# A change to a kernel

A Trainium2 kernel in raw Bass. Each change is traced through the code before it is run; then its result is given, and at the end why.

## The inputs

From the reference program:

~~~python
D_MODEL = 1024
BATCH = 1
SEQ = 512
DEPTH = 2
GRID_W = 64
CHUNK = 128
EPS = 1e-6
MIX_WIDTH = D_MODEL
RET_HEADS = 8
RET_DH = (MIX_WIDTH // 2) // RET_HEADS
RET_WIDTH = RET_HEADS * RET_DH
ROPE_BASE = 10000.0
NA_HEADS = 8
NA_DH = (MIX_WIDTH // 2) // NA_HEADS
NA_WIDTH = NA_HEADS * NA_DH
NA_WIN_R = 8
NA_WIN_C = 16
NA_QBLK = 16
AB_IN_DIM = 4 * RET_WIDTH + 3 * NA_WIDTH
SSD_INNER = 2 * D_MODEL
SSD_HEADDIM = 64
SSD_HEADS = SSD_INNER // SSD_HEADDIM
SSD_GROUPS = 4
SSD_HPG = SSD_HEADS // SSD_GROUPS
SSD_STATE = 128
SSD_CONV = 5
SSD_XBC = SSD_INNER + 2 * SSD_GROUPS * SSD_STATE
SSD_IN_DIM = SSD_INNER + SSD_XBC + 2 * SSD_HEADS
FFN_DIM = 2816
FFN_CONV = 3
N_EVEN = (DEPTH + 1) // 2
N_ODD = DEPTH // 2
CHUNK_2 = 64
N_MIXERS = 4
N_A = len(range(0, DEPTH, N_MIXERS))
N_B = len(range(1, DEPTH, N_MIXERS))
N_C = len(range(2, DEPTH, N_MIXERS))
N_D = len(range(3, DEPTH, N_MIXERS))
Q_BLOCK = 128
MLA_HEADS = 16
MLA_NOPE = 64
MLA_ROPE = 32
MLA_V = 64
def setup_inputs(seed=0):
    out = dict(first_inputs(seed))
    for name, value in second_inputs(seed + 1).items():
        if name != "x":
            out[name + "_2"] = value
    return out
def setup_inputs(seed=0):
    import zlib
    import numpy as np
    out = dict(_drawn_inputs(seed))
    spreads = {}
    factors = {'c_conv_b': 2.952,
     'norm_mix_2': 6.07,
     'norm_ffn_2': 3.682,
     'mla_q_norm_2': 8.0,
     'mla_kv_norm_2': 8.0,
     'mla_q_gain_2': 8.0,
     'mla_k_gain_2': 8.0,
     'mlstm_head_norm_2': 8.0}
    for name, (base, spread) in spreads.items():
        noise = np.random.default_rng([zlib.crc32(name.encode()), seed]).standard_normal(out[name].shape)
        drawn = base * np.exp(spread * noise) if base else spread * noise
        out[name] = __import__('jax').numpy.asarray(drawn.astype(out[name].dtype))
    for name, factor in factors.items():
        out[name] = (out[name] * factor).astype(out[name].dtype)
    return out
~~~

## The kernel

This version passes the check below. Parts that the changes do not touch are left out, as marked.

~~~python
import math
from contextlib import ExitStack
import numpy as np
import concourse.bass as bass
from concourse import mybir
F32 = mybir.dt.float32
F32R = mybir.dt.float32r
ALU = mybir.AluOpType
ACT = mybir.ActivationFunctionType
AX = mybir.AxisListType
P = 128
SEQ = 512
DM = 1024
KT = DM // P
NT = SEQ // P
EPS = 1e-6
HD = 64
BLOCK = 8 * P
RET_HEADS = 8
NA_HEADS = 8
GRID_W = 64
ROWS = SEQ // GRID_W
WIN_R, WIN_C, QBLK = 8, 16, 16
SPAN = QBLK + WIN_C
FFN_TILES = 2816 // P
SSD_HEADS, SSD_GROUPS = 32, 4
MLA_HEADS, MLA_QK, MLA_NOPE, MLA_ROPE = 16, 96, 64, 32
Q_RANK, KV_RANK = 384, 256
ML_HEADS = 4
GATE_CAP = 15.0
# ... lines 31 to 37 stand in the diff
NEG = -1e30
STREAM = [("ab_in", 28), ("ab_out", 8), ("up0", 44), ("down0", 22), ("c_in", 41), ("c_out", 16),
          ("up1", 44), ("down1", 22), ("mla_d", 6), ("mla_q", 6), ("mla_kv", 4),
          ("mla_o", 8), ("mlp_up0", 32), ("mlp_down0", 32), ("ml_in", 25), ("ml_out", 8),
          ("mlp_up1", 32), ("mlp_down1", 32)]
FIRST = {}
_at = 0
for _name, _n in STREAM:
    FIRST[_name] = _at
    _at += _n
NBLOCKS = _at
COLS = [("mix_pre", 16), ("mix_post", 16), ("ffn_pre", 16), ("ffn_post", 16), ("mix2", 16), ("ffn2", 16),
        ("gn_g", 4), ("lgam", 16), ("cw", 5 * 24), ("cb", 24), ("dskip", 16), ("cnorm", 16),
        ("fw", 2 * 3 * 44), ("fb", 2 * 44), ("qn", 3), ("kvn", 2), ("qgn", 1), ("qgr", 1), ("kgr", 1), ("kgn", 1), ("even32", 1), ("odd32", 1),
        ("bif", 1), ("hnorm", 8), ("dtb", 1), ("alog", 1)]
COL = {}
_at = 0
for _name, _n in COLS:
    COL[_name] = _at
    _at += _n
NCOLS = _at
TABLES = {"base": [("ident", P), ("ones", P)],
          "ab": [("blk64", P), ("centre", P), ("cos", SEQ), ("sin", SEQ), ("dist", WIDE - 1), ("namask", 3 * 256)],
          "step": [("stepF", WIDE), ("stepB", WIDE)],
          "mla": [("mmask", SEQ), ("mcos", SEQ), ("msin", SEQ), ("mrot", P), ("half", P)]}
TABLE_WORDS = {k: sum(n for _, n in v) for k, v in TABLES.items()}
RPB_READ = 48 * 15
def shape_tables():
# ... lines 66 to 68 left out
    def rotation(half, width, first):
        m = np.zeros((P, width), f)
        for c in range(width):
            if c % (2 * half) < half:
                m[first + c + half, c] = -1.0
            else:
                m[first + c - half, c] = 1.0
        return m
    def angles(half, base_row, rows):
        inv = (f(1.0) / (f(10000.0) ** (np.arange(half, dtype=f) / f(half)))).astype(f)
# ... lines 79 to 81 left out
        for r in range(rows):
            c[base_row + r], s[base_row + r] = cos[r % half], sin[r % half]
# ... lines 84 to 96 left out
    t = {"ident": np.eye(P), "ones": np.ones((P, P)),
# ... lines 98 to 102 left out
         "half": p // HD == np.arange(P)[None, :] // HD}
    return {k: np.concatenate([t[n].astype(f) for n, _ in v], 1) for k, v in TABLES.items()}
class At:
# ... lines 106 to 109 left out
    def half(self):
# ... lines 111 to 125 left out
def build(nc, A, stop=None):
    with ExitStack() as ctx:
        sems = {}
        def sem(name):
            if name not in sems:
                sems[name] = ctx.enter_context(nc.semaphore(name))
            return sems[name]
# ... lines 133 to 160 left out
        quarter_lo, _ = place("quarter_lo", 7 * QUARTER, F32R, at=arena_at + MLP_TILES * SEQ + 4 * 2 * QUARTER)
        odd_lo, _ = place("odd_lo", QUARTER, F32R, at=sq_at + QUARTER)
        tok_hi, _ = place("tok_hi", 4 * 2 * QUARTER, F32R, at=arena_at + MLP_TILES * SEQ)
        tok_lo, _ = place("tok_lo", 4 * 2 * QUARTER, F32R, at=m_at)
        ident, ones = base_t[:, 0:P], base_t[:, P:2 * P]
        bank = [ctx.enter_context(nc.psum_tensor(f"bank{i}", [P, SEQ], F32)) for i in range(8)]
# ... lines 167 to 209 left out
        def extra(b):
            return 5 * PAIRS * sum(b >= FIRST[f"mlp_down{f}"] for f in range(2))
# ... lines 212 to 216 left out
        def sp_stream(sp):
# ... lines 218 to 220 left out
            for i in map(At, range(4, 32)):
                sp.wait_ge(sem("w_used"), i.value(1, -3))
# ... lines 223 to 225 left out
            for lo, hi in ((32, rows), (rows, Z0 + 5), (Z0 + 5, Z0 + 18), (Z0 + 18, first_pair(0) + 2)):
# ... lines 227 to 231 left out
                for i in tiles(sp, lo, hi) if lo != Z0 + 5 else map(At, range(lo, hi)):
                    sp.wait_ge(sem("w_used"), i.value(1, -3))
# ... lines 234 to 236 left out
            for f in range(2):
                sp_pairs(sp, f)
                rest = FIRST[f"mlp_down{f}"] + 4
                for i in tiles(sp, rest, NBLOCKS if f else first_pair(1) + 2):
                    sp.wait_ge(sem("w_used"), i.value(1, extra(rest) - 3))
# ... lines 242 to 269 left out
        def dve_split_quarter(dve, i, q):
            at = i % 4 * BLOCK + q * 2 * P
            dve.wait_ge(sem("w_hi"), i + 1)
            ins = dve.tensor_tensor(wlo[:, at:at + 2 * P], wraw[:, at:at + 2 * P], whi[:, at:at + 2 * P], ALU.subtract)
            if q == 3:
                ins.then_inc(sem("w_lo"), 1)
        def dve_split(dve, i):
            if i.base >= NBLOCKS:
                return
            slot = i.base % 4
            dve.wait_ge(sem("w_hi"), i.value(1, 1 + extra(i.base)))
            dve.tensor_tensor(low_home(i), wraw[:, slot * BLOCK:(slot + 1) * BLOCK],
                              whi[:, slot * BLOCK:(slot + 1) * BLOCK], ALU.subtract).then_inc(sem("w_lo"), 1)
        def dve_split_half(dve, i, part):
            at = i.base % 4 * BLOCK + part * (BLOCK // 2)
            dve.wait_ge(sem("w_hi"), i.base + 1)
            ins = dve.tensor_tensor(wlo[:, at:at + BLOCK // 2], wraw[:, at:at + BLOCK // 2], whi[:, at:at + BLOCK // 2],
                                    ALU.subtract)
            if part:
                ins.then_inc(sem("w_lo"), 1)
        def low_home(i):
# ... lines 291 to 297 stand in the diff
            at = (i.base % 4) * BLOCK + c
            return whi[:, at:at + n], low_home(i)[:, c:c + n]
        def three(pe, out, w, a, start, stop):
            (wh, wl), (ah, al) = w, a
            pe.matmul(out, wh, ah, start=start, stop=False)
            pe.matmul(out, wh, al, start=False, stop=False)
            return pe.matmul(out, wl, ah, start=False, stop=stop)
        def hn_parts(k):
            return hnhi[:, k * SEQ:(k + 1) * SEQ], hnlo[:, k * SEQ:(k + 1) * SEQ]
        def act_exp_ln(act):
            act.preload_act_table_set("natural_log_exp_and_others")
        UP_OF = ["ab_in", "up0", "c_in", "up1", "mla_d", "mlp_up0", "ml_in", "mlp_up1"]
        NORM_G = [("mix_pre", 0), ("ffn_pre", 0), ("mix_pre", 8), ("ffn_pre", 8),
                  ("mix2", 0), ("ffn2", 0), ("mix2", 8), ("ffn2", 8)]
        POSTED = (1, 2, 3, 4)
        def act_rsqrt(act, src, dst, scale, eps, done, lo=0, hi=P, power=-0.5):
            act_order(act, act.activation(dst, src, ACT.Ln, bias=const(eps, lo, hi), scale=scale))
            act.activation(dst, dst, ACT.Exp, scale=power).then_inc(sem(done), 1)
        X_PIECES = (0, 2, 4)
        def act_norm(act, n):
            g, g0 = NORM_G[n]
            for m in range(KT):
                if n == 0:
                    if m == 0:
                        act.wait_ge(sem("x_loaded0"), 32)
                    elif m in X_PIECES:
                        act.wait_ge(sem(f"x_loaded{X_PIECES.index(m)}"), 16)
# ... lines 325 to 412 left out
        def pe_up(pe, name, norm, segments, between=None):
# ... lines 414 to 419 left out
            for lo, hi, read, more in segments:
                for m in tiles(pe, max(lo, first), hi):
                    i = m + b0
                    pe.wait_ge(sem("w_lo"), i.value(1, 1 + extra(b0)))
# ... lines 424 to 429 left out
                    mm.then_inc(sem("w_used"), 1)
                    if between and m.r is None:
                        between(pe, m.base)
        def pe_up_first(pe, b0, norm, lags):
            def weights(b):
                pe.wait_ge(sem("w_lo"), b0 + b + 1 + extra(b0))
            for s in range(KT + max(lags[-1], 1)):
                for b, lag in enumerate(lags):
                    if lag:
                        continue
                    if s < KT:
# ... lines 441 to 444 left out
                        (wh, wl), high = w_parts(At(b0 + b), s * P), hn_parts(s)[0]
                        pe.matmul(bank[b][:, :], wh, high, start=s == 0, stop=False)
                        pe.matmul(bank[b][:, :], wl, high, start=False, stop=False)
                for b, lag in enumerate(lags):
# ... lines 449 to 462 left out
                    if k == KT - 1:
                        mm.then_inc(sem("w_used"), 1)
        def wait_up(eng, name, m):
            eng.wait_ge(sem("w_used"), m.value(1, FIRST[name] + 1 + extra(FIRST[name])))
        def act_high(act, name, k):
            src, ready, _ = MIXERS[name]
            ready(act, k)
            if k.base >= 2:
                act.wait_ge(sem("w_used"), k.value(1, FIRST[name] - 1 + extra(FIRST[name])))
# ... lines 472 to 477 left out
        def split_at(name, K, k):
            return k.r is not None or {"c_out": 2, "ml_out": 1}.get(name, 0) <= k.base < K - 1
# ... lines 480 to 487 left out
        def dve_down(dve, name, K, begun):
            b0 = FIRST[name]
            for lo, hi in ((0, 4), (4, K - 2), (K - 2, K)):
                for k in tiles(dve, lo, hi):
                    if lo or k.base >= begun:
                        dve_low_part(dve, name, k)
                    if name == "c_out" and (k.r is not None or k.base < K - 2):
# ... lines 495 to 497 left out
                    if name == "ml_out" and k.r is None and k.base in (1, 3):
                        dve_ml_gate(dve, 2 + k.base // 3)
        def pe_down(pe, name, K, d, free):
# ... lines 501 to 507 left out
            for lo, hi in ((2, last),) if name in FIRST_ROWS else ((0, 1), (1, last)):
                for k in tiles(pe, lo, hi):
                    pe.wait_ge(sem("a_lo"), k.value(1, A0[name] + 1))
                    pe.wait_ge(sem("w_lo"), k.value(1, b0 + 1 + extra(b0)))
# ... lines 512 to 515 left out
                    mm.then_inc(sem("w_used"), 1)
            skew = K - 1 - last
            for s in range(KT + 2 * skew):
                if s in (0, 2 * skew):
                    k = last + (s > 0)
                    pe.wait_ge(sem("a_lo"), A0[name] + k + 1)
                    pe.wait_ge(sem("w_lo"), b0 + k + 1 + extra(b0))
                if skew and s < KT:
                    mm = part(At(K - 2), s)
                    if s == KT - 1:
                        mm.then_inc(sem("w_used"), 1)
                if s >= 2 * skew:
                    m = s - 2 * skew
                    part(At(K - 1), m).then_inc(sem("down_done" if m < KT - 1 else "w_used"), 1)
            if d < 4:
                pe_post(pe, d)
        def pe_down_first(pe, name):
            for k, lo, hi in FIRST_ROWS[name]:
                if name == "c_out" and (k, lo) == (1, 2):
                    pe_ssd_total(pe, 3)
                if name == "ml_out" and (k, lo) == (1, 0):
                    pe_ml_total(pe, 3)
                pe_row(pe, name, k, lo, hi)
        def pe_row(pe, name, k, lo, hi):
            if lo == 0:
                pe.wait_ge(sem("a_lo"), A0[name] + k + 1)
                pe.wait_ge(sem("w_lo"), FIRST[name] + k + 1 + extra(FIRST[name]))
# ... lines 543 to 546 left out
            if hi == KT:
                mm.then_inc(sem("w_used"), 1)
# ... lines 549 to 552 left out
        def wait_down(eng, name, K, d, m):
            if m < KT - 1:
                eng.wait_ge(sem("down_done"), 7 * d + m + 1)
            else:
                eng.wait_ge(sem("w_used"), FIRST[name] + K + extra(FIRST[name]))
# ... lines 558 to 635 left out
        D_OF = {"ab_out": (0, 8), "down0": (1, 22), "c_out": (2, 16), "down1": (3, 22),
                "mla_o": (4, 8), "mlp_down0": (5, 32), "ml_out": (6, 8), "mlp_down1": (7, 32)}
# ... lines 638 to 648 left out
        def act_ffn_up(act, f):
            b0 = FIRST[f"up{f}"]
            for lo, hi in ((0, 4), (4, 40), (40, 44)):
                for m in tiles(act, lo, hi):
# ... lines 653 to 658 left out
                    if m.base >= 4:
                        act.wait_ge(sem("ffn_hidden"), m.half().value(1, 22 * f - 1))
# ... lines 661 to 665 left out
        def dve_ffn_up(dve, f):
            b0 = FIRST[f"up{f}"]
            for lo, hi in ((0, 4), (4, 40), (40, 44)):
                for m in tiles(dve, lo, hi):
# ... lines 670 to 679 left out
                        dve_next(dve, f"up{f}", m)
                    c, u = cbuf(m), ubuf(m)
                    dve.wait_ge(sem("ffn_center"), m.value(1, 44 * f + 1))
                    dve.scalar_tensor_tensor(out=c[:, 1:SEQ], in0=u[:, 0:SEQ - 1], scalar=col("fw", m + 132 * f),
                                             in1=c[:, 1:SEQ], op0=ALU.mult, op1=ALU.add).then_inc(sem("ffn_left"), 1)
                    dve.wait_ge(sem("ffn_left"), m.value(1, 44 * f + 1))
                    dve.scalar_tensor_tensor(out=c[:, 0:SEQ - 1], in0=u[:, 1:SEQ], scalar=col("fw", m + (132 * f + 88)),
                                             in1=c[:, 0:SEQ - 1], op0=ALU.mult, op1=ALU.add).then_inc(sem("ffn_conv"), 1)
                    if m.base % 2 == 1:
                        p = m.half()
                        dve.wait_ge(sem("ffn_conv"), m.value(1, 44 * f + 1))
                        dve.wait_ge(sem("ffn_gelu"), p.value(1, 22 * f + 1))
                        dve.tensor_tensor(tile(p), cbuf(m + -1), c, ALU.mult).then_inc(sem("ffn_hidden"), 1)
        def pe_ffn_up(pe, f, norm):
            pe_up(pe, f"up{f}", norm, [(2, 4, None, 0), (4, 44, "ffn_u", 44 * f - 3)])
        def pair_counts(order):
            return {q: i + 1 for i, q in enumerate(order)}
        def before(*steps):
            return [(q, n) for q, n in steps if 0 <= n < PAIRS]
# ... lines 699 to 707 stand in the diff
            return first_pair(f) + extra(first_pair(f)) + USED[q, n]
        def split(f, q, n):
            return first_pair(f) + extra(first_pair(f)) + SPLIT[q, n]
        def plain_used(f, m):
            return FIRST[f"mlp_up{f}"] + extra(first_pair(f)) + m + 1
        def relu_done(f, m):
            return 32 * f + m + 1
        POOL_SUMS, COPIES, DVE_SUMS = 1 + 4 * PAIRS + MLP_TILES, 5 + 2 * PAIRS, 7 + 2 * PAIRS
        TOKEN_SUMS = ("t3", "t1", "t2", "t4")
        SUM_AT = {"s1": 0, "s2": 1, "s3": 2, "s4": 3}
        def pool_summed(f, q, n):
            return POOL_SUMS * f + 1 + 4 * n + SUM_AT[q] + 1
        def hidden_scaled(f, m):
            return POOL_SUMS * f + 1 + 4 * PAIRS + m + 1
        def z_copied(f, n):
            return COPIES * f + 5 + 2 * n + 1
# ... lines 724 to 734 stand in the diff
            a = TOKEN_AT[t] * 2 * QUARTER
            return slice(a, a + 2 * QUARTER) if k is None else slice(a + k * HALF_N, a + (k + 1) * HALF_N)
        def sum_raw(q):
            return over_a[:, SUM_AT[q] * SEQ:(SUM_AT[q] + 1) * SEQ]
        def block_raw(f, n, q):
            i = first_pair(f) + 2 * n + (q in ("a21", "a22"))
            a = i % 4 * BLOCK + (q in ("a12", "a22")) * QUARTER
            return wraw[:, a:a + QUARTER]
        def wait_block(eng, f, n, second):
# ... lines 744 to 751 stand in the diff
            if q == "a22" and n % 2:
                return odd_lo[:, :]
            a = ("a11", "s1", "a12", "s2", "s3", "s4", "a22").index(q) * QUARTER
            return quarter_lo[:, a:a + QUARTER]
        def pair_bank(n, c):
            return bank[3 * (n % 2) + "xwz".index(c)][:, 0:HALF_N]
        def pair_tile(n, second, half):
            return tile(PLAIN + 2 * n + second)[:, half * HALF_N:(half + 1) * HALF_N]
        def w_copy(n):
            return sq[:, n % 2 * HALF_N:(n % 2 + 1) * HALF_N]
        def sp_pairs(sp, f):
            for i in (first_pair(f) + 2, first_pair(f) + 3):
                sp.wait_ge(sem("w_lo"), i - 3 + extra(i))
# ... lines 765 to 771 stand in the diff
            pool.wait_ge(sem("sum_copied"), COPIES * f + 1)
            pool.wait_ge(sem("norm_added"), 6 + 2 * f)
            b = over_a[:, :].rearrange("p (k s) -> p k s", k=4)
            pool.tensor_tensor(mT[:, token("t1")].rearrange("p (k s) -> p k s", k=4), b[:, :, HALF_N:SEQ], b[:, :, 0:HALF_N],
                               ALU.subtract).then_inc(sem("sum_pool"), 1)
            pool.wait_ge(sem("sum_pool"), POOL_SUMS * f + 1)
            pool.wait_ge(sem("sum_dve"), DVE_SUMS * f + 1)
            for n in range(PAIRS):
                wait_block(pool, f, n, 0)
                wait_block(pool, f, n, 1)
                if n:
                    pool.wait_ge(sem("w_lo"), split(f, "s1", n - 1))
                pool.tensor_tensor(sum_raw("s1"), block_raw(f, n, "a21"), block_raw(f, n, "a22"), ALU.add)\
                    .then_inc(sem("sum_pool"), 1)
                if n:
                    pool.wait_ge(sem("w_lo"), split(f, "s2", n - 1))
                pool.wait_ge(sem("sum_pool"), pool_summed(f, "s1", n))
                pool.tensor_tensor(sum_raw("s2"), sum_raw("s1"), block_raw(f, n, "a11"), ALU.subtract)\
                    .then_inc(sem("sum_pool"), 1)
                if n:
                    pool.wait_ge(sem("w_lo"), split(f, "s3", n - 1))
                pool.tensor_tensor(sum_raw("s3"), block_raw(f, n, "a11"), block_raw(f, n, "a21"), ALU.subtract)\
                    .then_inc(sem("sum_pool"), 1)
                if n:
                    pool.wait_ge(sem("w_lo"), split(f, "s4", n - 1))
                pool.wait_ge(sem("sum_pool"), pool_summed(f, "s2", n))
                pool.tensor_tensor(sum_raw("s4"), block_raw(f, n, "a12"), sum_raw("s2"), ALU.subtract)\
                    .then_inc(sem("sum_pool"), 1)
            pool.wait_ge(sem("norm_rstd"), 6 + 2 * f)
            for m in range(MLP_TILES):
                pool.wait_ge(sem("mlp_hidden"), relu_done(f, m))
                pool.tensor_tensor(tile(m), tile(m), rstd[:, :], ALU.mult).then_inc(sem("sum_pool"), 1)
        def act_mlp_up(act, f):
            name, norm = f"mlp_up{f}", 5 + 2 * f
            g, g0 = NORM_G[norm]
            def hidden_square(m):
                act.wait_ge(sem("mlp_relu"), relu_done(f, m))
                act.activation(tile(m), tile(m), ACT.Square).then_inc(sem("mlp_hidden"), 1)
            def token_high(t):
                if t == "t1":
                    act.wait_ge(sem("sum_pool"), POOL_SUMS * f + 1)
                else:
                    act.wait_ge(sem("sum_dve"), DVE_SUMS * f + {"t3": 1, "t2": 2, "t4": 3}[t])
# ... lines 815 to 821 stand in the diff
                    act.wait_ge(sem("sum_pool"), pool_summed(f, q, n))
                    src = sum_raw(q)
                else:
                    wait_block(act, f, n, q == "a22")
                    src = block_raw(f, n, q)
                act.activation(quarter_hi(f, q, n), src, ACT.Copy).then_inc(sem("w_hi"), 1)
# ... lines 828 to 834 stand in the diff
            def relu_c(n):
                act.wait_ge(sem("sum_dve"), c_summed(f, n))
                act.activation(pair_tile(n, 1, 1), pair_tile(n, 1, 1), ACT.Relu)
            def relu_w(n):
                act.wait_ge(sem("w_used"), used(f, "s4", n))
                act.activation(pair_tile(n, 0, 1), pair_bank(n, "w"), ACT.Relu).then_inc(sem("mlp_relu"), 1)
            def relu_x(n):
                act.wait_ge(sem("w_used"), used(f, "a12", n))
                act.activation(pair_tile(n, 0, 0), pair_bank(n, "x"), ACT.Relu)
            def relu_z(n):
                act.wait_ge(sem("w_used"), used(f, "a22", n))
                act.activation(pair_tile(n, 1, 0), pair_bank(n, "z"), ACT.Relu).then_inc(sem("mlp_relu"), 1)
            def copy_w(n):
                act.wait_ge(sem("w_used"), used(f, "s1", n))
                if n >= 2:
                    act.wait_ge(sem("sum_dve"), c_summed(f, n - 2))
                act.activation(w_copy(n), pair_bank(n, "w"), ACT.Copy).then_inc(sem("sum_copied"), 1)
            for m in range(PLAIN):
                if m == 0:
                    for j in range(KT):
                        act_square(act, j)
                    act_split(act, At(FIRST[name] + 3))
                    for j in range(4):
# ... lines 858 to 889 stand in the diff
                if n:
                    relu_w(n - 1)
                    hidden_square(PLAIN + 2 * (n - 1))
                relu_x(n)
                if n + 1 < PAIRS:
                    high("a12", n + 1)
                else:
                    act_split(act, At(FIRST[f"mlp_down{f}"]))
                if n:
                    relu_z(n - 1)
                if n + 1 < PAIRS:
                    high("a22", n + 1)
                if n:
                    hidden_square(PLAIN + 2 * (n - 1) + 1)
            act.wait_ge(sem("w_lo"), split(f, "s4", PAIRS - 1))
            act_high(act, f"mlp_down{f}", At(0))
            act_high(act, f"mlp_down{f}", At(1))
            act.wait_ge(sem("w_used"), used(f, "s2", PAIRS - 1))
            act_split(act, At(FIRST[f"mlp_down{f}"] + 1))
            relu_c(PAIRS - 1)
            relu_w(PAIRS - 1)
            hidden_square(MLP_TILES - 2)
            relu_z(PAIRS - 1)
            hidden_square(MLP_TILES - 1)
            act.wait_ge(sem("w_used"), used(f, "a22", PAIRS - 1))
        def dve_mlp_up(dve, f):
            name, norm = f"mlp_up{f}", 5 + 2 * f
            g, g0 = NORM_G[norm]
            def tokens(t):
                half = slice(0, HALF_N) if t == "t4" else slice(HALF_N, SEQ)
                if t == "t3":
                    dve.wait_ge(sem("sum_copied"), COPIES * f + 1)
                if t == "t2":
                    dve.wait_ge(sem("sum_pool"), POOL_SUMS * f + 1)
                if t == "t4":
                    dve.wait_ge(sem("sum_dve"), DVE_SUMS * f + 2)
                    dve.wait_ge(sem("norm_sum"), norm + 1)
                for j in range(4):
                    less = over_a[:, j * SEQ + HALF_N:(j + 1) * SEQ] if t == "t3" else mT[:, token("t1" if t == "t2" else "t2", j)]
                    ins = dve.scalar_tensor_tensor(out=mT[:, token(t, j)], in0=xt(4 + j)[:, half], scalar=col(g, g0 + 4 + j),
                                                   in1=less, op0=ALU.mult, op1=ALU.subtract)
                ins.then_inc(sem("sum_dve"), 1)
            def token_lows(t):
                dve.wait_ge(sem("sum_copied"), COPIES * f + 1 + TOKEN_SUMS.index(t) + 1)
                if t == "t1":
                    dve.wait_ge(sem("sum_dve"), DVE_SUMS * f + 2)
                if t == "t2":
                    dve.wait_ge(sem("sum_dve"), DVE_SUMS * f + 3)
# ... lines 938 to 945 stand in the diff
            def sum_w(n):
                dve.wait_ge(sem("w_used"), used(f, "s2", n))
                dve.wait_ge(sem("sum_copied"), w_copied(f, n))
                dve.tensor_tensor(pair_bank(n, "w"), pair_bank(n, "z"), w_copy(n), ALU.add).then_inc(sem("sum_dve"), 1)
            def sum_c(n):
                dve.wait_ge(sem("w_used"), used(f, "s3", n))
                dve.tensor_tensor(pair_tile(n, 1, 1), pair_bank(n, "z"), w_copy(n), ALU.add).then_inc(sem("sum_dve"), 1)
            for m in range(PLAIN):
# ... lines 954 to 960 stand in the diff
                if m == 2:
                    tokens("t2")
                    tokens("t4")
# ... lines 964 to 991 stand in the diff
                    dve_split(dve, At(FIRST[f"mlp_down{f}"]))
                if n + 1 < PAIRS:
                    low("a22", n + 1)
            sum_w(PAIRS - 1)
            dve_low_part(dve, f"mlp_down{f}", At(0))
            sum_c(PAIRS - 1)
            dve_low_part(dve, f"mlp_down{f}", At(1))
            dve_split(dve, At(FIRST[f"mlp_down{f}"] + 1))
        def pe_mlp_up(pe, f, norm):
            pe_up(pe, f"mlp_up{f}", norm, [(2, 4, None, 0), (4, PLAIN, "mlp_relu", 32 * f - 3)])
            def product(q, n, c, start=False):
                pe.wait_ge(sem("w_lo"), split(f, q, n))
                out, hi, lo = pair_bank(n, c), quarter_hi(f, q, n), quarter_low(q, n)
                t = {"s1": "t1", "s2": "t2", "s3": "t3", "a22": "t4"}.get(q)
                if t and n == 0:
                    pe.wait_ge(sem("sum_dve"), token_low(f, t))
                for j in range(4):
                    if t:
                        ah, al = tok_hi[:, token(t, j)], tok_lo[:, token(t, j)]
                    else:
                        half = slice(HALF_N, SEQ) if q == "s4" else slice(0, HALF_N)
                        ah, al = (a[:, half] for a in hn_parts(j if q == "a11" else 4 + j))
                    wh, wl = hi[:, j * P:(j + 1) * P], lo[:, j * P:(j + 1) * P]
                    if start:
                        mm = three(pe, out, (wh, wl), (ah, al), j == 0, j == 3)
                    else:
                        pe.matmul(out, wh, ah, start=False, stop=False, skip_group_check=True)
                        pe.matmul(out, wh, al, start=False, stop=False, skip_group_check=True)
                        mm = pe.matmul(out, wl, ah, start=False, stop=j == 3, skip_group_check=True)
# ... lines 1021 to 1027 stand in the diff
                        pe.wait_ge(sem("mlp_relu"), relu_done(f, 5))
                    product("s1", n, "w", True)
                if n:
                    pe.wait_ge(sem("sum_dve"), w_summed(f, n - 1))
                    product("s3", n - 1, "z")
                    product("s4", n - 1, "w")
                if n < PAIRS:
                    pe.wait_ge(sem("sum_copied"), z_copied(f, n))
                    product("a12", n, "x")
                if n == PAIRS - 1:
                    product("s2", n, "z")
                if n:
                    pe.wait_ge(sem("sum_dve"), c_summed(f, n - 1))
                    product("a22", n - 1, "z")
                if n < PAIRS - 1:
                    product("s2", n, "z")
        def dve_softplus(dve, k, y, t, stages=(0, 1, 2, 3)):
            u, w, c, r, l = t
            if 0 in stages:
# ... lines 1047 to 1073 left out
        def pe_scores(pe, n0, items, n, before):
            before(pe, n)
# ... lines 1076 to 1084 left out
        def pe_softmax(pe, n0, items, soft, turned, turn_banks, first, before, hook, begun, part=None):
# ... lines 1086 to 1108 left out
            for n in range(lo, hi):
                if begun <= n < N:
                    pe_scores(pe, n0, items, n, before)
# ... lines 1112 to 1335 left out
        def act_ret_table(act, h):
            t, dist = ret_table(h), ab["dist"]
            if h == 2:
                act.wait_ge(sem("w_used"), FIRST["ab_in"] + 28)
# ... lines 1340 to 1415 left out
        def na_item(n):
            j, b = divmod(n, 4)
            chunks = [SHIFT.index(KEY0[b]), SHIFT.index(KEY0[b] + P)]
# ... lines 1419 to 1437 left out
        def pool_na_tables(pool):
            pool.wait_ge(sem("tables_loaded"), 16)
            pool.wait_ge(sem("side_loaded"), 16)
            pool.wait_ge(sem("w_used"), FIRST["ab_in"] + 28)
# ... lines 1442 to 1632 left out
        def dve_z(dve, j):
            dve.wait_ge(sem("w_used"), Z0 + j + 1)
# ... lines 1635 to 1756 left out
        def pe_ssd(pe):
# ... lines 1758 to 1773 left out
            def z_rows(j, lo, hi):
                if lo == 0:
                    pe.wait_ge(sem("w_lo"), Z0 + j + 1)
# ... lines 1777 to 1780 left out
                if hi == KT:
                    mm.then_inc(sem("w_used"), 1)
# ... lines 1783 to 1787 left out
            for q in range(2 * SSD_HEADS):
                value(q)
                if q in Z_STEPS:
                    i = Z_STEPS.index(q)
# ... lines 1792 to 1808 left out
        def act_ssd(act):
            def square(j):
# ... lines 1811 to 1813 left out
                elif j:
# ... lines 1815 to 1851 left out
            act_high(act, "c_out", At(0))
            act_high(act, "c_out", At(1))
# ... lines 1854 to 1856 left out
            act_split(act, At(FIRST["c_out"] + 3))
# ... lines 1858 to 1863 left out
        def dve_ssd(dve):
# ... lines 1865 to 1875 left out
            for q in range(64):
# ... lines 1877 to 1885 left out
                if q - 2 in Z_STEPS and Z_STEPS.index(q - 2) % 2 == 1:
                    dve_z(dve, 2 + Z_STEPS.index(q - 2) // 2)
                if q in (36, 38):
                    dve_gained(dve, At(q // 2 - 18))
            dve_low_part(dve, "c_out", At(0))
            skip(15)
            dve_low_part(dve, "c_out", At(1))
            dve_split(dve, At(FIRST["c_out"] + 3))
# ... lines 1894 to 1984 left out
        def dve_latent_norm(dve, i):
            a, b, g, _ = RMS[i]
            if i:
                dve.wait_ge(sem("w_used"), FIRST["mla_d"] + 6)
# ... lines 1989 to 2027 left out
        def wait_proj(eng, i):
            if LAST[i]:
                eng.wait_ge(sem("w_used"), PROJ[i][0] + 1)
            else:
                eng.wait_ge(sem("proj_done"), i + 1 - sum(LAST[:i]))
        def pe_mla_proj(pe):
            def wait_read(i):
# ... lines 2035 to 2037 left out
                elif kind == "q":
                    pe.wait_ge(sem("pair_read"), j + 1)
                elif kind == "k":
# ... lines 2041 to 2043 left out
            def project(i):
                b, c, kt, k0 = PROJ[i]
                pe.wait_ge(sem("w_lo"), b + 1)
# ... lines 2047 to 2050 left out
                elif earlier:
                    wait_read(earlier[-1])
                elif i == 0:
# ... lines 2054 to 2056 left out
                mm.then_inc(sem("w_used" if LAST[i] else "proj_done"), 1)
            def turn_rope(g):
# ... lines 2059 to 2061 left out
                elif g == 1:
                    pe.wait_ge(sem("q_sin"), 1)
                elif g == 2:
# ... lines 2065 to 2072 left out
            def query_sums(p):
# ... lines 2074 to 2076 left out
                for b in range(NT):
                    c = 2 * (4 * p + b)
                    mm = pe.matmul(bank[1][:, c:c + 2], pair_squares(p)[:, b * P:(b + 1) * P],
                                   wide(mla["half"][:, 0:1], [HD, 2]), start=True, stop=True)
                mm.then_inc(sem("head_sum"), 1)
            def key_sums(j):
# ... lines 2083 to 2087 left out
                pe.matmul(bank[6][:, :], mla["half"], pair_squares(8 + j), start=True, stop=True)\
# ... lines 2089 to 2120 left out
        def act_mla_proj(act):
# ... lines 2122 to 2125 left out
            def read(i):
# ... lines 2127 to 2135 left out
                elif kind == "q":
# ... lines 2137 to 2140 left out
                elif kind == "k":
# ... lines 2142 to 2194 left out
        def dve_mla_proj(dve):
            def rope(g):
# ... lines 2197 to 2199 left out
                elif g == 1:
# ... lines 2201 to 2255 left out
        def nothing(eng, n=None):
            pass
        def pe_mla_soft(pe, part):
            def before(pe, n):
                if n == 0:
                    pe.wait_ge(sem("pair_read"), 8)
                    pe.wait_ge(sem("q_built"), 4)
                if n % 4 == 0:
                    pe.wait_ge(sem("head_normed"), n // 4 + 1)
# ... lines 2265 to 2276 left out
            pe_softmax(pe, len(NA_ITEMS), MLA_ITEMS, mla_soft, mla_turned, mla_turn_banks, first, before, hook, 0, part)
# ... lines 2278 to 2465 left out
        def pe_ml(pe):
# ... lines 2467 to 2485 left out
            def gate_rows(j, lo, hi):
                i = FIRST["ml_in"] + ML_O + j
                if lo == 0:
                    pe.wait_ge(sem("w_lo"), i + 1 + extra(i))
# ... lines 2490 to 2492 left out
                if hi == KT:
                    mm.then_inc(sem("w_used"), 1)
# ... lines 2495 to 2516 left out
        def act_ml(act):
            def invert(h):
# ... lines 2519 to 2523 left out
                if h >= 2:
                    act.wait_ge(sem("ml_out"), 2 * (h - 1))
# ... lines 2526 to 2568 left out
            act_high(act, "ml_out", At(0))
            act_high(act, "ml_out", At(1))
# ... lines 2571 to 2574 left out
            act_split(act, At(FIRST["ml_out"] + 2))
            gates(4, 8)
            root(3)
        def dve_ml_gate(dve, h):
            dve.wait_ge(sem("group_rstd"), h + 1 + 4)
            for i in range(2):
# ... lines 2581 to 2584 left out
                dve.tensor_tensor(y, y, tile(16 + 2 * h + i), ALU.mult).then_inc(sem("ml_out"), 1)
        def dve_ml(dve):
# ... lines 2587 to 2607 left out
            for n in range(16):
# ... lines 2609 to 2631 left out
                if n == 14:
                    dve_ml_gate(dve, 1)
                    dve_low_part(dve, "ml_out", At(0))
# ... lines 2635 to 2637 left out
            dve_low_part(dve, "ml_out", At(1))
            dve_next(dve, "ml_in", At(ML_O + 7))
            gate_read(7)
            dve_split(dve, At(FIRST["ml_out"] + 2))
        def ml_ready(eng, k):
            eng.wait_ge(sem("ml_out"), k.value(1, 1))
# ... lines 2644 to 2646 left out
            if m == 0:
                pe.wait_ge(sem("ml_read"), 25)
            if m == 1:
                pe.wait_ge(sem("ml_masked"), 16)
                pe.wait_ge(sem("ml_h"), 6)
                pe.wait_ge(sem("group_rstd"), 3 + 4)
            if m == 5:
                pe.wait_ge(sem("ml_h"), 8)
            if m == 7:
                pe.wait_ge(sem("group_rstd"), 4 + 4)
        def hidden(kind, base):
            def ready(eng, k):
                eng.wait_ge(sem(kind), k.value(1, base + 1))
            return ready
        def hidden_banks(kind, total):
            def free(pe, m):
                if m < 4:
                    pe.wait_ge(sem(kind), total - 3 + m)
            return free
        def pair_banks(total):
            def free(pe, m):
                if m < 6:
                    pe.wait_ge(sem("mlp_relu"), total - {0: 2, 1: 2, 2: 2, 3: 1, 4: 1, 5: 0}[m])
            return free
        MIXERS = {"ab_out": (ab_src, ab_ready, ab_free), "c_out": (ssd_src, ssd_ready, ssd_free),
                  "mla_o": (mla_src, mla_ready, mla_banks), "ml_out": (ml_src, ml_ready, ml_banks)}
        BANKS_FREED = {"ab_out": (4, 0, 1, 5, 2, 3, 6, 7), "mla_o": (0, 1, 4, 2, 3, 6, 7, 5),
                       "c_out": (5, 3, 2, 1, 0, 6, 7, 4), "ml_out": (1, 2, 3, 4, 5, 6, 0, 7), "mlp_down0": (6, 7, 0, 1, 2, 3, 4, 5),
                       "mlp_down1": (6, 7, 0, 1, 2, 3, 4, 5)}
        for f in range(2):
            MIXERS[f"down{f}"] = (tile, hidden("ffn_hidden", 22 * f), hidden_banks("ffn_u", 44 * (f + 1)))
            MIXERS[f"mlp_down{f}"] = (tile, hidden("sum_pool", hidden_scaled(f, 0) - 1), pair_banks(32 * (f + 1)))
        POST = {0: ("mix_post", 0), 1: ("ffn_post", 0), 2: ("mix_post", 8), 3: ("ffn_post", 8)}
        FIRST_ROWS = {"ab_out": ((0, 4, 6), (1, 4, 6), (0, 6, 8), (1, 6, 8)),
                      "mla_o": ((0, 3, 5), (1, 3, 5), (0, 5, 8), (1, 5, 8)),
                      "c_out": ((0, 0, 7), (1, 0, 2), (1, 2, 6), (0, 7, 8), (1, 6, 7), (1, 7, 8)),
                      "ml_out": ((0, 0, 4), (1, 0, 4), (0, 4, 8), (1, 4, 8))}
        def begun(name):
            return 2
        def act_out(act, name):
            d, K = D_OF[name]
            act_down(act, name, K, begun(name))
            if d < 4:
                act_post(act, name, K, d)
            if d < 7:
                act_norm(act, d + 1)
        def dve_out(dve, name):
            d, K = D_OF[name]
            dve_down(dve, name, K, begun(name))
            if d < 4:
                dve_post(dve, name, K, d, *POST[d])
# ... lines 2698 to 2722 left out
        def _(pool):
# ... lines 2724 to 2744 left out
            pool.wait_ge(sem("w_used"), used(0, "a22", PAIRS - 1))
# ... lines 2746 to 2750 left out
        def _(act):
# ... lines 2752 to 2764 left out
            act_out(act, "c_out")
# ... lines 2766 to 2772 left out
            act_out(act, "mlp_down0")
            act_ml_up(act)
            act_ml(act)
            act_out(act, "ml_out")
            act_mlp_up(act, 1)
            act_out(act, "mlp_down1")
        @block.vector
        def _(dve):
# ... lines 2781 to 2792 left out
            dve_out(dve, "c_out")
# ... lines 2794 to 2799 left out
            dve_out(dve, "mlp_down0")
# ... lines 2801 to 2803 left out
            dve_out(dve, "ml_out")
            dve_mlp_up(dve, 1)
            dve_out(dve, "mlp_down1")
        @block.tensor
        def _(pe):
# ... lines 2809 to 2818 left out
            pe_out(pe, "c_out")
# ... lines 2820 to 2825 left out
            pe_out(pe, "mlp_down0")
            pe_ml_up(pe)
            pe_ml(pe)
            pe_out(pe, "ml_out")
            pe_mlp_up(pe, 1, 7)
            pe_out(pe, "mlp_down1")
def lay_out(inp):
# ... lines 2833 to 2838 left out
    def padded(w, first, total):
        out = np.zeros((w.shape[0], total), w.dtype)
# ... lines 2841 to 2916 left out
~~~

## The check

Each version is built for the chip and then run in the instruction-level simulator with its race detector on. The run must end, and the outputs must be finite and agree with the reference within bounds. A version can fail by a data race, a semaphore race, a deadlock, NaN or inf, wrong values, a read of memory that it has not written, or a refusal by the build. The simulator fills memory that was never written with NaN and refuses most reads of bytes that still belong to an earlier tile.

## Change 1, to the kernel above

~~~diff
--- before.py
+++ after.py
@@ -31,7 +31,7 @@
 FGATE = 32
 NGATE = FGATE + ML_HEADS
 MLP_TILES = 4 * DM // P
-PLAIN = 8
+PLAIN = 6
 PAIRS = (MLP_TILES - PLAIN) // 2
 QUARTER = 4 * P
 WIDE = 897
@@ -291,7 +291,7 @@
             for f in range(2):
                 n = i.base - FIRST[f"mlp_up{f}"] - PLAIN + 2
                 if i.r is None and n in (0, 1):
-                    return quarter_lo[:, (3 + 2 * n) * QUARTER:(5 + 2 * n) * QUARTER]
+                    return quarter_lo[:, 2 * n * QUARTER:(2 * n + 2) * QUARTER]
             at = i.base % 4 * BLOCK
             return wlo[:, at:at + BLOCK]
         def w_parts(i, c, n=P):
@@ -699,9 +699,10 @@
         USED = pair_counts([s for c in range(PAIRS + 1) for s in before(
             ("a11", c), ("s1", c), ("s3", c - 1), ("s4", c - 1), ("a12", c), *((("s2", c), ("a22", c - 1)) if c == PAIRS - 1 else
                                                                            (("a22", c - 1), ("s2", c))))])
-        SPLIT = pair_counts([s for c in range(PAIRS) for s in (before(("a11", 0), ("s1", 0), ("a12", 0)) if c == 0 else [])
-                             + [("s2", c)] + (before(("a22", 0)) if c == 0 else [])
-                             + before(("a11", c + 1), ("s1", c + 1), ("s3", c), ("s4", c), ("a12", c + 1), ("a22", c + 1))])
+        SPLIT = pair_counts([(q, 0) for q in ("a11", "s1", "a22", "a12", "s2", "s3")]
+                            + [("a11", 1), ("s1", 1), ("s4", 0), ("a12", 1), ("a22", 1)]
+                            + [s for c in range(1, PAIRS) for s in [("s2", c)] + before(
+                                ("a11", c + 1), ("s1", c + 1), ("s3", c), ("s4", c), ("a12", c + 1), ("a22", c + 1))])
         def first_pair(f):
             return FIRST[f"mlp_up{f}"] + PLAIN
         def used(f, q, n):
@@ -724,11 +725,11 @@
         def w_copied(f, n):
             return COPIES * f + 5 + 2 * n + 2
         def w_summed(f, n):
-            return DVE_SUMS * f + 7 + 2 * n + 1
+            return DVE_SUMS * f + 7 + (2 * n + 1 if n else 0)
         def c_summed(f, n):
             return DVE_SUMS * f + 7 + 2 * n + 2
         def token_low(f, t):
-            return DVE_SUMS * f + 3 + TOKEN_SUMS.index(t) + 1
+            return DVE_SUMS * f + (8 if t == "t4" else 3 + TOKEN_SUMS.index(t) + 1)
         TOKEN_AT = {"t4": 0, "t3": 1, "t1": 2, "t2": 3}
         HALF_N = SEQ // 2
         def token(t, k=None):
@@ -744,8 +745,8 @@
             i = first_pair(f) + 2 * n + second
             eng.wait_ge(sem(f"w_loaded{i % 4}"), i // 4 * 16 + 16)
         def quarter_hi(f, q, n):
-            freed, half = {"a11": (4, 0), "s1": (4, 1), "a12": (5, 0), "s2": (5, 1), "s3": (6, 0), "s4": (6, 1),
-                           "a22": (7, n % 2)}[q]
+            freed, half = {"a11": (4, 0), "s1": (4, 1), "a12": (5, 0), "s2": (5, 1), "s3": (2, 0), "s4": (2, 1),
+                           "a22": (3, n % 2)}[q]
             a = (FIRST[f"mlp_up{f}"] + freed) % 4 * BLOCK + half * QUARTER
             return whi[:, a:a + QUARTER]
         def quarter_low(q, n):
@@ -765,7 +766,7 @@
                 sp_load(sp, At(i))
             for i in range(first_pair(f) + 4, FIRST[f"mlp_down{f}"] + 4):
                 n = (i - first_pair(f)) // 2 - 2
-                sp.wait_ge(sem("w_lo"), split(f, "a22", n))
+                sp.wait_ge(sem("w_lo"), max(split(f, q, n) for q in ("a11", "a12", "a22")))
                 sp.wait_ge(sem("sum_pool"), pool_summed(f, "s4", n))
                 sp_load(sp, At(i))
         def pool_pairs(pool, f):
@@ -815,7 +816,7 @@
                 act.activation(tok_hi[:, token(t)], mT[:, token(t)], ACT.Copy).then_inc(sem("sum_copied"), 1)
             def high(q, n):
                 if n == 0 or (q, n) == ("a22", 1):
-                    act.wait_ge(sem("w_used"), plain_used(f, {"a11": 4, "s1": 4, "a12": 5, "s2": 5, "s3": 6, "s4": 6, "a22": 7}[q]))
+                    act.wait_ge(sem("w_used"), plain_used(f, {"a11": 4, "s1": 4, "a12": 5, "s2": 5, "s3": 2, "s4": 2, "a22": 3}[q]))
                 else:
                     act.wait_ge(sem("w_used"), used(f, q, n - 2 if q == "a22" else n - 1))
                 if q in SUM_AT:
@@ -828,7 +829,7 @@
             def copy_z(n):
                 act.wait_ge(sem("w_used"), used(f, "a11", n))
                 if n == 0:
-                    act.wait_ge(sem("mlp_relu"), relu_done(f, 6))
+                    act.wait_ge(sem("mlp_relu"), relu_done(f, 2))
                 if n >= 2:
                     act.wait_ge(sem("mlp_relu"), relu_done(f, PLAIN + 2 * (n - 2) + 1))
                 act.activation(pair_bank(n, "z"), pair_bank(n, "x"), ACT.Copy).then_inc(sem("sum_copied"), 1)
@@ -858,32 +859,33 @@
                         ins = act.activation(over_a[:, j * SEQ:(j + 1) * SEQ], xt(j), ACT.Copy, scale=col(g, g0 + j))
                     ins.then_inc(sem("sum_copied"), 1)
                     act_norm_rstd(act, norm, -1.0)
-                elif m <= 5:
+                elif m <= 3:
                     act_next(act, name, At(m))
                 if m == 1:
                     token_high("t3")
                 if m == 2:
                     token_high("t1")
+                if m == 4:
+                    high("a11", 0)
+                    high("s1", 0)
+                    high("a22", 0)
+                if m == 5:
+                    high("a12", 0)
+                    high("s2", 0)
                 hidden_square(m)
-                if m == 4:
+                if m == 3:
                     token_high("t2")
                     token_high("t4")
-                if m == 5:
-                    high("a11", 0)
-                if m == 6:
-                    high("s1", 0)
-                    high("a12", 0)
             for n in range(PAIRS):
-                high("s2", n)
-                if n == 0:
-                    high("a22", 0)
+                high("s2" if n else "s3", n)
                 copy_z(n)
                 if n + 1 < PAIRS:
                     high("a11", n + 1)
                 copy_w(n)
                 if n + 1 < PAIRS:
                     high("s1", n + 1)
-                high("s3", n)
+                if n:
+                    high("s3", n)
                 if n:
                     relu_c(n - 1)
                 high("s4", n)
@@ -938,8 +940,6 @@
                 dve.tensor_tensor(tok_lo[:, token(t)], mT[:, token(t)], tok_hi[:, token(t)], ALU.subtract)\
                     .then_inc(sem("sum_dve"), 1)
             def low(q, n):
-                if n == 0 and q in ("s2", "s3", "s4", "a22"):
-                    dve.wait_ge(sem("w_used"), plain_used(f, PLAIN - 1 if q in ("s4", "a22") else PLAIN - 2))
                 dve.wait_ge(sem("w_hi"), split(f, q, n))
                 src = sum_raw(q) if q in SUM_AT else block_raw(f, n, q)
                 dve.tensor_tensor(quarter_low(q, n), src, quarter_hi(f, q, n), ALU.subtract).then_inc(sem("w_lo"), 1)
@@ -954,7 +954,7 @@
                 if m == 0:
                     dve_first_split(dve, name, norm)
                     tokens("t3")
-                elif m <= 5:
+                elif m <= 3:
                     dve_next(dve, name, At(m))
                 wait_up(dve, name, At(m))
                 dve.tensor_scalar(tile(m), bank[m % 4][:, :], 0.0, None, ALU.max).then_inc(sem("mlp_relu"), 1)
@@ -964,28 +964,30 @@
                 if m == 3:
                     token_lows("t3")
                     token_lows("t1")
-                if m == 5:
+                if m == 4:
                     token_lows("t2")
-                    token_lows("t4")
-                if m == 6:
                     low("a11", 0)
                     low("s1", 0)
+                    low("a22", 0)
             low("a12", 0)
             for n in range(PAIRS):
                 if n > 1:
                     sum_w(n - 1)
                 low("s2", n)
                 if n == 0:
-                    low("a22", 0)
+                    low("s3", 0)
                 if n + 1 < PAIRS:
                     low("a11", n + 1)
                     low("s1", n + 1)
                 if n:
                     sum_c(n - 1)
-                low("s3", n)
-                if n == 0:
+                if n:
+                    low("s3", n)
+                else:
                     sum_w(0)
                 low("s4", n)
+                if n == 0:
+                    token_lows("t4")
                 if n + 1 < PAIRS:
                     low("a12", n + 1)
                 else:
@@ -1021,7 +1023,7 @@
                 mm.then_inc(sem("w_used"), 1)
             for n in range(PAIRS + 1):
                 if n < PAIRS:
-                    pe.wait_ge(sem("mlp_relu"), relu_done(f, (4, 7)[n] if n < 2 else PLAIN + 2 * (n - 2)))
+                    pe.wait_ge(sem("mlp_relu"), relu_done(f, (4, 3)[n] if n < 2 else PLAIN + 2 * (n - 2)))
                     product("a11", n, "x", True)
                 if n < PAIRS:
                     if n == 0:
~~~

### Trace

1. Hunks in order.
   - `PLAIN` goes from 8 to 6, so `PAIRS` goes from 12 to 13.
   - `low_home` puts the lows of plain blocks 4 and 5 in quarters 0-1 and 2-3 of `quarter_lo`.
   - `SPLIT` is reordered for pair 0.
   - `w_summed` and `token_low` are renumbered on `sum_dve`.
   - `quarter_hi` homes change from 6, 7 to 2, 3.
   - `sp_pairs` waits on a maximum of three splits.
   - `high` and `copy_z` wait on other plain tiles.
   - The ACT and DVE schedules move, and a DVE `w_used` wait is removed from `low`.
   - PE's wait for pair 1 becomes `relu_done(f, 3)`.

2. `SPLIT` against ACT. At m=4 ACT issues a11, s1, a22 of pair 0, and at m=5 it issues a12, s2. Trip n=0 gives s3(0), a11(1), s1(1), s4(0), a12(1), a22(1). Trip 1 gives s2(1), a11(2), s1(2), s3(1), s4(1), a12(2), a22(2). Trip 12 gives s2, s3, s4. The total is 11 + 11·7 + 3 = 91 = 7·13, in the order of `SPLIT`. DVE issues its lows in the same order, with `low("a12", 0)` after the plain loop. The `w_hi` and `w_lo` numbers therefore match.

3. `sum_dve` is 1-3 for tokens t3, t2, t4 and 4-6 for lows t3, t1, t2. `sum_w(0)` is 7, the t4 lows are 8, `sum_c(0)` is 9, `sum_w(1)` is 10, and `sum_c(1)` is 11. `w_summed(0)` = 7, `w_summed(1)` = 7+3 = 10, `c_summed(0)` = 9, and `token_low("t4")` = 8. `DVE_SUMS` = 7+26 = 33 = 3+4+13+13. All agree.

4. Does the removed `w_used` wait in `low` expose `quarter_lo`? Plain 4's low fills quarters 0-1 (a11, s1), and plain 5's fills 2-3 (a12, s2). DVE waits `w_hi` for each quarter, and ACT raised it only after `plain_used` 4 for a11 and s1, or 5 for a12 and s2. Quarters 4-6 no longer hold a plain low. That wait is replaced by a transitive one.

5. High halves. With f=0, `FIRST["mlp_up0"]` is 249 and plain blocks 0-5 use slots 1,2,3,0,1,2. Homes 4, 5, 2, 3 are slots 1, 2, 3, 0, last used by exactly the plain tile that `high` waits for. Down block 281 takes slot 1 after `relu_x(12)`, which waits for a12(12); PE issues a11 and s1 of pair 12 before that, and the Trainium skill says matmuls complete in program order. Down 282 waits for s2(12).

6. Raw blocks. Pair 0 is blocks 255 and 256, loaded by the main stream. Blocks 257 and 258 wait `w_lo` 254 and 255, the splits of 253 and 254, which held their slots. Block 259 replaces 255 after `max(split(...))`, which is a12(0), and after the pool's s4(0). Block 284 gives n = 12. The bounds hold.

7. Does the earlier issue deadlock? ACT at m=4 needs plain 4 used and pool s1(0); the pool needs blocks 255 and 256, which need plain 3 used. DVE at m=4 does its ReLU before the lows, so ACT's `hidden_square(4)` can follow. PE's plain 5 low was split at DVE m=3, on the lead of two that the printed calls imply. `sum_w(0)` waits s2(0), whose low precedes it, and PE's a22(0) waits for 8 and then 9. No cycle appears. The body of `act_next` is left out.

8. Banks at the start. Pair 0 uses banks 0, 1, 2, last held by plain 4, 5, 2. PE waits `relu_done(f, 4)` and `relu_done(f, 5)`, and `copy_z(0)` waits `relu_done(f, 2)`. Pair 1's x bank 3 was plain 3's, covered by `relu_done(f, 3)`.

9. Banks at the end. `pair_bank` is `bank[3 * (n % 2) + ...]`. The last pair was n=11, odd, in banks 3, 4, 5. It is now n=12, even, in banks 0, 1, 2. Who guards these before `mlp_down` reuses them? `pair_banks` is unchanged: `total - {0: 2, 1: 2, 2: 2, 3: 1, 4: 1, 5: 0}[m]`. Read by bank number, that suits a last pair in 3, 4, 5: x and w after `relu_w`, z after `relu_z`.

10. Numbers for f=0, `total` = 32. `relu_z(11)` brings `mlp_relu` to 30, `relu_w(12)` to 31, `relu_z(12)` to 32. Bank 1 is read by `relu_w(12)` and bank 2 by `relu_z(12)`. By bank number, PE writes both at 30, before either read is known to be done. The use of `m` in `pe_down` is left out. If it is instead the position in `BANKS_FREED` (6, 7, 0, 1, 2, ...), bank 2 is position 4 and waits for 31, still one short of `relu_z(12)`. Both readings leave bank 2 open.

11. Does another wait close it? The down row k=0 waits for `a_lo` and `w_lo` of its first block. ACT issues `act_high(..., At(0))` and the split of the first down block before `relu_w(12)` and `relu_z(12)`. DVE's `dve_low_part(..., At(0))` follows only `sum_w(12)`. Thus neither wait carries the ReLU reads. `relu_x(12)` is covered, since it precedes the down split on ACT. The last ACT wait on a22(12) holds ACT, not PE. In `pe_down` the segment `(0, 1)` puts k=0 ahead of k=1, so later waits come too late.

12. PE therefore goes from a22(12) into the first down row and may write bank 2 while ACT is due to read or reading `pair_bank(12, "z")`. The skill states that TensorE writing and ScalarE reading the same bank and quadrant at once is a collision with no hardware arbitration. The same holds for f=1.

13. Weighing: the counters, orders and slot homes examined close. The parity of `PAIRS` does not: the guard table still describes a last pair in banks 3-5. The loss of ordering is present on every schedule, though the timing may or may not corrupt data. The forecast is a race report on PSUM bank 1 or 2 between the last pair's ReLU on ACT and the first down row on PE.

Verdict before the run: it fails with a data race (chance of passing: 9 in 100).

### Result

The version failed with a data race.

~~~text
PsumBankConflict: PSUM bank conflict (core 0): PE WRITE(bank1) and the earlier Activation READ(bank1) both use PSUM bank 1, partitions 0-31, and nothing orders them: the earlier instruction is Activation instruction #1545 and engine PE is only synchronized with Activation instructions through #1541.
Prior Instruction I-4734 : ACT Activation wait:S[w_used]>=345 out=[dt.float32@arena_63_set+15616:[[24094, 128], [1, 256]]] in=[dt.float32@bank1_set:[[512, 128], [1, 256]], 0, 1, 0] func=ActivationFunctionType.Relu  update:S[mlp_relu]++1
Current Instruction I-16954 :  PE Matmult wait:S[mlp_relu]>=30 out=[dt.float32@bank1_set:[[512, 128], [1, 512]]] in=[dt.float32r@ahi_55_set:[[1024, 128], [1, 512]], dt.float32r@whi_52_set+1152:[[4096, 128], [1, 128]]] start_tensor_calc=True stop_tensor_calc=False tile_size=(128, 128) tile_position=(0, 0) 
~~~

## Trying a fix

Steps 9-12 found this. PE's bank-1 write waits `mlp_relu` >= 30; Activation #1545 is `relu_w(12)`, which raises 31, and PE is ordered only through #1541. `pair_banks` must follow the last pair into banks 0-2; `BANKS_FREED` carries the same stale order.

~~~diff
--- before.py
+++ after.py
@@ -2669,11 +2669,11 @@
             def free(pe, m):
                 if m < 6:
-                    pe.wait_ge(sem("mlp_relu"), total - {0: 2, 1: 2, 2: 2, 3: 1, 4: 1, 5: 0}[m])
+                    pe.wait_ge(sem("mlp_relu"), total - {0: 1, 1: 1, 2: 0, 3: 2, 4: 2, 5: 2}[m])
             return free
         MIXERS = {"ab_out": (ab_src, ab_ready, ab_free), "c_out": (ssd_src, ssd_ready, ssd_free),
                   "mla_o": (mla_src, mla_ready, mla_banks), "ml_out": (ml_src, ml_ready, ml_banks)}
         BANKS_FREED = {"ab_out": (4, 0, 1, 5, 2, 3, 6, 7), "mla_o": (0, 1, 4, 2, 3, 6, 7, 5),
-                       "c_out": (5, 3, 2, 1, 0, 6, 7, 4), "ml_out": (1, 2, 3, 4, 5, 6, 0, 7), "mlp_down0": (6, 7, 0, 1, 2, 3, 4, 5),
-                       "mlp_down1": (6, 7, 0, 1, 2, 3, 4, 5)}
+                       "c_out": (5, 3, 2, 1, 0, 6, 7, 4), "ml_out": (1, 2, 3, 4, 5, 6, 0, 7), "mlp_down0": (6, 7, 3, 4, 5, 0, 1, 2),
+                       "mlp_down1": (6, 7, 3, 4, 5, 0, 1, 2)}
         for f in range(2):
             MIXERS[f"down{f}"] = (tile, hidden("ffn_hidden", 22 * f), hidden_banks("ffn_u", 44 * (f + 1)))
~~~

Banks 3-5 wait for `relu_z(11)` at 30, banks 0 and 1 for `relu_w(12)` at 31, bank 2 for `relu_z(12)` at 32. ACT reaches both ReLUs without needing a down row, so no cycle arises. No count or space changes. The reordered rows rest on left-out users of `BANKS_FREED`, likely a plain order, and `f=1` or the down phase may hide another fault; a pass is expected. Chance of passing: 84 in 100.

The patched version passed the check.

The run confirms the table: PE now waits for 31 on banks 0 and 1 and 32 on bank 2, so the fault is cured in the simulator (the patched version was not run on a chip). Bank 0's 31 is one more than its last read needs, since `relu_x(12)` precedes `relu_z(11)` on ACT. The `BANKS_FREED` lines were not run alone, and their effect rests on left-out lines, as the forecast says.

## Why change 1 failed

The rule comes from the message and the Trainium skill: a TensorE write and a ScalarE read of one bank and quadrant need ordering, and hardware does not arbitrate.

In the passing kernel pair 11 was last, in banks 3-5. There 30 came at `relu_z(10)`, after every read of banks 0-2.

The result on a chip could be wrong where they overlap, and an early write with `start=True` would also replace unread products.

The trace in hindsight. The forecast before the first run was right, by the true cause. Steps 9 and 10 decided it: the parity of the last pair, and the table's waits set against its reads.

Step 7 has one false phrase, "waits for 8 and then 9". PE first executes `pe.wait_ge(sem("sum_dve"), c_summed(f, n - 1))`, which is 9, and `product` then asks for 8.

The message settles step 10's doubt: bank 1 waits at 30, so `m` is the bank number (position 3 would give 31). Bank 2, which the trace also named, had the same hole; the patched version waits there for 32. Step 7's lead of two rested on left-out lines.

To carry over. When a change alters the number of pairs that alternate between PSUM bank sets, recompute which banks the last pair holds, and check the next phase's per-bank wait values against the last read of each bank.
